# A change to a kernel

A Trainium2 kernel in raw Bass. Each change is traced through the code before it is run; then its result is given, and at the end why.

## The inputs

From the reference program:

~~~python
D_MODEL = 1024
BATCH = 1
SEQ = 256
DEPTH = 2
MIX_WIDTH = D_MODEL
A_HEADS = 8
A_HEAD_DIM = 64
IDX_HEADS = 8
IDX_DIM = 64
TOPK_MAX = 256
Q_BLOCK = 128
B_HEADS = 4
B_KEY_DIM = 64
B_VAL_DIM = 128
GATE_RANK = 16
GATE_TAU = 16.0
CHUNK = 64
D_FF = 2816
N_EXPERTS = 8
TOP_K_EXPERTS = 2
MOE_BLOCK = 256
N_DENSE = (DEPTH + 1) // 2
N_MOE = DEPTH // 2
DN_ALPHA = (2 * DEPTH) ** 0.25
DN_BETA = (8 * DEPTH) ** -0.25
NORM_EPS = 1e-5
A_Q_W = A_HEADS * A_HEAD_DIM
A_K_W = A_HEAD_DIM
A_V_W = A_HEAD_DIM
I_Q_W = IDX_HEADS * IDX_DIM
I_K_W = IDX_DIM
I_W_W = IDX_HEADS
B_Q_W = B_HEADS * B_KEY_DIM
B_K_W = B_HEADS * B_KEY_DIM
B_V_W = B_HEADS * B_VAL_DIM
B_G_W = B_HEADS * B_VAL_DIM
B_A_W = GATE_RANK
SEG_WIDTHS = (A_Q_W, A_K_W, A_V_W, I_Q_W, I_K_W, I_W_W, B_Q_W, B_K_W, B_V_W, B_G_W, B_A_W)
VALUE_SEGS = (2, 8)
PROJ_WIDTH = A_Q_W + A_K_W + A_V_W + I_Q_W + I_K_W + I_W_W + B_Q_W + B_K_W + B_V_W + B_G_W + B_A_W
kernel_name = 'hybrid_dsa_gla_deepnorm_moe'
def setup_inputs(seed: int = 0) -> dict:
    key = jax.random.key(seed)
    ks = jax.random.split(key, 20)
    f32 = jnp.float32
    nrm = lambda k, shape: jax.random.normal(k, shape, f32)
    col_scale = jnp.concatenate([
        jnp.full((w,), DN_BETA if i in VALUE_SEGS else 1.0, f32) for i, w in enumerate(SEG_WIDTHS)])
    return {
        'x': nrm(ks[0], (BATCH, SEQ, D_MODEL)),
        'c': nrm(ks[1], (BATCH, D_MODEL)),
        'w_in': nrm(ks[2], (DEPTH, D_MODEL, PROJ_WIDTH)) * (D_MODEL ** -0.5) * col_scale,
        'w_a2': nrm(ks[3], (DEPTH, GATE_RANK, B_HEADS * B_KEY_DIM)) * (GATE_RANK ** -0.5),
        'b_a': 0.1 * nrm(ks[4], (DEPTH, B_HEADS * B_KEY_DIM)),
        'gla_norm_g': 1.0 + 0.1 * nrm(ks[5], (DEPTH, B_VAL_DIM)),
        'w_out': nrm(ks[6], (DEPTH, MIX_WIDTH, D_MODEL)) * (MIX_WIDTH ** -0.5) * DN_BETA,
        'w_mod': nrm(ks[7], (DEPTH, D_MODEL, 6 * D_MODEL)) * (D_MODEL ** -0.5) * 0.1,
        'b_mod': 0.01 * nrm(ks[8], (DEPTH, 6 * D_MODEL)),
        'ln_g': 1.0 + 0.1 * nrm(ks[9], (DEPTH, 2, D_MODEL)),
        'ln_b': 0.02 * nrm(ks[10], (DEPTH, 2, D_MODEL)),
        'ffn_w_gate': nrm(ks[11], (N_DENSE, D_MODEL, D_FF)) * (D_MODEL ** -0.5),
        'ffn_w_up': nrm(ks[12], (N_DENSE, D_MODEL, D_FF)) * (D_MODEL ** -0.5),
        'ffn_w_down': nrm(ks[13], (N_DENSE, D_FF, D_MODEL)) * (D_FF ** -0.5) * DN_BETA,
        'w_router': nrm(ks[14], (N_MOE, D_MODEL, N_EXPERTS)) * (D_MODEL ** -0.5),
        'b_router': 0.01 * nrm(ks[15], (N_MOE, N_EXPERTS)),
        'moe_w_gate': nrm(ks[16], (N_MOE, N_EXPERTS, D_MODEL, D_FF)) * (D_MODEL ** -0.5),
        'moe_w_up': nrm(ks[17], (N_MOE, N_EXPERTS, D_MODEL, D_FF)) * (D_MODEL ** -0.5),
        'moe_w_down': nrm(ks[18], (N_MOE, N_EXPERTS, D_FF, D_MODEL)) * (D_FF ** -0.5) * DN_BETA,
    }
def setup_inputs(seed=0):
    import zlib
    import numpy as np
    out = dict(_drawn_inputs(seed))
    spreads = {}
    factors = {'b_a': 4.067, 'b_mod': 2.701, 'b_router': 21.744}
    for name, (base, spread) in spreads.items():
        noise = np.random.default_rng([zlib.crc32(name.encode()), seed]).standard_normal(out[name].shape)
        drawn = base * np.exp(spread * noise) if base else spread * noise
        out[name] = __import__('jax').numpy.asarray(drawn.astype(out[name].dtype))
    for name, factor in factors.items():
        out[name] = (out[name] * factor).astype(out[name].dtype)
    return out
~~~

## The kernel

This version passes the check below. Parts that the changes do not touch are left out, as marked.

~~~python
from contextlib import ExitStack
import concourse.bass as bass
from concourse import mybir
F32 = mybir.dt.float32
F32R = mybir.dt.float32r
I32 = mybir.dt.int32
ALU = mybir.AluOpType
ACT = mybir.ActivationFunctionType
AX = mybir.AxisListType
P = 128
D = 1024
KT = D // P
T = 256
# ... lines 14 to 45 left out
BLK = 32
NBLK = P // BLK
AQ, AK, AV, IQ, IK, IW, BQ, BK, BV, BG, BA = 0, 512, 576, 640, 1152, 1216, 1224, 1480, 1736, 2248, 2760
U_BQ, U_BA, U_BK, U_IQ0, U_IQ1, U_KEYS, U_AQ0, U_AQ1, U_BV0, U_BV1, U_BG0, U_BG1 = range(12)
W_IN_UNITS = [(BQ, 256), (BA - RANK, 2 * RANK), (BK, 256), (IQ, 256), (IQ + 256, 256), (IK, 72), (AQ, 256), (AQ + 256, 256),
              (BV, 256), (BV + 256, 256), (BG, 256), (BG + 256, 256)]
NIN = len(W_IN_UNITS)
W_OUT_ORDER = (0, 2, 1, 3)
NU = NIN + len(W_OUT_ORDER)
PLAIN = 2
NSPLIT = NU - PLAIN
KW = 200
MODS = [(0, 2), (0, 3), (0, 4), (1, 0), (1, 1), (1, 3), (1, 4), (0, 5), (1, 2), (1, 5)]
FIRST_MOD = 2
# ... lines 60 to 65 stand in the diff
X_AFTER = (9, 11)
HF0, HF1, YC0, YC1, X0 = range(5)
NROWBUF = X0 + 8
HF, YC = [HF0, HF1], [YC0, YC1]
ROW_BUF = (YC + YC + YC + HF + [YC0, X0 + 4, X0 + 2, X0 + 3] + HF + [X0 + i for i in range(8)] + HF
           + (HF + YC) * 10
           + YC + HF + [YC0, X0 + 6, X0 + 4, X0 + 5] + HF + [X0 + i for i in range(4)] + HF)
PT_BANK = (6, 7, 0, 1, 3, 0)
TOKEN_BANK = {1: ((1, 2), (4, 5)), 2: ((0, 1), (2, 3)), 3: ((1, 2), (0, 3))}
KT_ORDER = (4, 5, 6, 7, 0, 1, 2, 3)
YT_BANK, YT_PAIR = (6, 7, 0, 3), (2, 3, 0, 1)
HEAD_GROUPS = [(0, range(p, 8, 2), 128) for p in range(2)] + [(1, range(g + p, g + p + 4, 2), 256) for g in (0, 4) for p in range(2)]
NG = len(HEAD_GROUPS)
def hybrid_decoder(nc, x, c, w_in, w_a2, b_a, gla_norm_g, w_out, w_mod, b_mod, ln_g, ln_b,
# ... lines 80 to 82 left out
    with ctx:
        top = [16640]
        def place(name, shape, dt=F32, at=None):
            size = 4
            for n in shape[1:]:
                size *= n
            size = (size + 31) // 32 * 32
            if at is None:
                at = top[0]
                top[0] += size
            return nc.alloc_sbuf_tensor_at(name, shape, dt, offset=at)
        def sem(name):
            return ctx.enter_context(nc.semaphore(name))
        x_sb = place("x_sb", [P, TT, D])
# ... lines 97 to 103 left out
        ycat = place("ycat", [P, TT, D])
        rows_at = top[0]
        g_row = place("g_row", [P, D])
        lng_row = place("lng_row", [P, D])
        lnb_row = place("lnb_row", [P, D])
# ... lines 109 to 113 left out
        ones = place("ones", [P, T])
# ... lines 115 to 128 left out
        ln_mod = place("ln_mod", [P, 3, 2, KT], at=stage_at)
        c_act = place("c_act", [P, KT])
# ... lines 131 to 151 left out
        over = top[0]
        raw_g1 = place("raw_g1", [P, KT, FC])
        raw_u1 = place("raw_u1", [P, KT, FC])
        raw_d0 = place("raw_d0", [P, 2, D])
        raw_d1 = place("raw_d1", [P, 2, D])
        d_H = place("d_H", [P, 2, D], F32R)
        d_L = place("d_L", [P, 2, D], F32R)
# ... lines 159 to 161 left out
        d10_H = place("d10_H", [P, 2, D], F32R, at=over - 24 * 1024)
        d10_L = place("d10_L", [P, 2, D], F32R, at=over - 16 * 1024)
        hidT10_H = place("hidT10_H", [P, 2, 2, P], F32R, at=over + 24 * 1024)
        hidT10_L = place("hidT10_L", [P, 2, 2, P], F32R, at=over + 26 * 1024)
# ... lines 166 to 168 left out
        top[0] = over
# ... lines 170 to 199 left out
        pT1 = place("pT1", [P, 16, P], at=hfull_at)
# ... lines 201 to 212 left out
        mod_first = place("mod_first", [P, KT, 2 * D], at=over)
        top[0] = spare_at
        mod_acc = [place(f"mod_acc{i}", [P, D]) for i in range(2)]
        assert top[0] <= 229344, top[0]
        mod_row = [[place(f"mod_row{l}_{i}", [P, D], at=at) for i, at in enumerate(
            [hfull_at, hfull_at + 4096, ycat_at, ycat_at + 4096] + [over + (32 if l else 48) * 1024 + 4096 * j for j in range(4 if l else 8)]
            + [over + 56 * 1024, over + 60 * 1024, over + 64 * 1024] * l)]
            for l in range(DEPTH)]
        u_at = [over - 48 * 1024, over - 40 * 1024, over - 8 * 1024, hidT_at]
        uh_at = [over - 32 * 1024, over - 24 * 1024, over - 16 * 1024]
        u_raw = [place(f"u_raw{i}", [P, KT, UNITC], at=at) for i, at in enumerate(u_at)]
        u_low = [place(f"u_low{i}", [P, KT, UNITC], F32R, at=at) for i, at in enumerate(u_at)]
        u_high = [place(f"u_high{i}", [P, KT, UNITC], F32R, at=at) for i, at in enumerate(uh_at)]
        raw_at = [over + 8192 * i for i in (0, 1, 2, 3, 6, 7, 8, 9, -6, -5, -4, -3, -2, -1)]
        assert over + 80 * 1024 <= end
        raw_w = [place(f"raw_w{i}", [P, 2, WMAX], at=raw_at[i]) for i in range(NRAW)]
        one_P = place("one_P", [P, TT, 2, SLOTS], F32R, at=over + 40 * 1024)
        heT = [place(f"heT{i}", [P, GROUPS, 8, 32], at=hidT_at + 3072 * i) for i in range(2)]
        he = place("he", [P, GROUPS, 256], at=hidT_at + 8192)
        xg = place("xg", [P, 2, KT, SLOTS], at=hTH_at)
        y_sum = place("y_sum", [P, D], at=hTL_at)
        last_G = place("last_G", [P, TT, GROUPS, P], at=hTL_at)
# ... lines 235 to 240 stand in the diff
        xL0 = place("xL0", [P, D], F32R, at=over + 36 * 1024)
        xL1 = place("xL1", [P, D], F32R, at=hfull_at + 4096)
        xH, xL = [xH0, xH1], [xL0, xL1]
        XB, XB_ORDER = ((4, 5), (6, 3)), ((0, 0), (1, 0), (1, 1), (0, 1))
        yH = place("yH", [P, D], F32R, at=hfull_at)
        yL = place("yL", [P, D], F32R, at=spare_at + 4096)
        gate3_row = mod_acc[0]
        bank = [ctx.enter_context(nc.psum_tensor(f"bank{i}", [P, 512], F32)) for i in range(8)]
        s = {}
        for name in """const c_ld x_ld stage_ld stage2_ld small_ld rows_ld wa2_ld pads stageT cols_rd cact mod_sum ik row_rd mod_ps modT x_ln xT_ps hfull hT_H hT_L
            brow_ld gn_ld wH wL proj evac idx_ps relu idxacc dve_chain act_chain pool_chain z_ps az decay
            qe ke kx_e kfac_rd gla_in hfull_a lnm wo at_ps at_sb at_msk o_ps ssq rms lg_ps lg_sb nmax pexp pt_ps pt_sb pv_ps ycat
# ... lines 253 to 259 stand in the diff
        w_ld = [sem(f"s_w_ld{i}") for i in range(4)]
        f_ld = {k: [sem(f"s_f_ld_{k}{i}") for i in range(3)] for k in "gud"}
        m_ld = [sem(f"s_m_ld{i}") for i in range(NRAW)]
        block = ctx.enter_context(nc.Block())
        def step_rows(q):
            n = ROWS_DENSE + sum(ROWS_AT_STEP[:q])
            return range(n, n + ROWS_AT_STEP[q])
        def row_landed(n):
            return 16 + 16 * sum(ROW_BUF[i] == ROW_BUF[n] for i in range(n + 1))
        def row_before(n):
            return max((i for i in range(n) if ROW_BUF[i] == ROW_BUF[n]), default=None)
        def gate_up_in(q):
            if q == 2:
                return gu_in1[:, :, 0:FC], gu_in1[:, :, FC:2 * FC]
            b = (q + 1) % 2
# ... lines 275 to 303 left out
        def _(sp):
            for i, (a, k) in enumerate(FIRST_ROWS):
                sp.dma_start(mod_first[:, k, a * D:(a + 1) * D], w_mod[0, k * P:(k + 1) * P, a * D:(a + 1) * D]).then_inc(mod_ld[i], 16)
# ... lines 307 to 311 left out
            def load_mod_rows(*rows):
                for n in rows:
                    m, l, a, k = MOD_ROWS[n]
                    mix = int(n >= ROWS_MIX1)
                    before = row_before(n)
                    if before is not None:
                        sp.wait_ge(s["row_rd"], before + 1)
                    if n == 0:
                        sp.wait_ge(s["mod_ps"], 1)
                    if n in (6, 66):
                        sp.wait_ge(s["proj"], mix * NU + U_KEYS + 1)
                    if n in (12, 72):
                        sp.wait_ge(s["pv_ps"], 2 * mix + 2)
                    if n in (9, 69):
                        sp.wait_ge(s["at_ps"], 3 * mix + 3)
                    if n == 14:
                        sp.wait_ge(s["pv_ps"], 2)
# ... lines 329 to 336 left out
                    sp.dma_start(mod_row[mix][ROW_BUF[n]][:], w_mod[l, k * P:(k + 1) * P, a * D:(a + 1) * D])\
                        .then_inc(row_ld[ROW_BUF[n]], 16)
            def unit_load(l, u):
# ... lines 340 to 348 left out
                for src, at in unit_parts(l, u):
                    sp.dma_start(u_raw[u % 4][:, :, at:at + src.shape[-1]], src.rearrange("(k p) f -> p k f", p=P))\
                        .then_inc(w_ld[u % 4], 16)
            rows_after_unit = ({3: (0, 1), 4: (2, 3), 5: (4, 5), 8: (6, 7), 9: (8, 9, 10, 11), 15: (12, 13)},
                               {5: (64, 65), 8: (66, 67), 9: (68, 69, 70, 71), 15: (72, 73)})
            def mixer_loads(l):
                for u in range(NU):
                    unit_load(l, u)
                    load_mod_rows(*rows_after_unit[l].get(u, ()))
            mixer_loads(0)
            def dense_gu(q):
                if q == 0:
                    sp.wait_ge(s["yT_L"], 4)
                elif q == 1:
# ... lines 363 to 368 stand in the diff
                f = slice(q * FC, (q + 1) * FC)
                g_in, u_in = gate_up_in(q)
                sp.dma_start(g_in, ffn_w_gate[0, :, f].rearrange("(k p) f -> p k f", p=P)).then_inc(f_ld["g"][2 if q == 2 else b], 16)
                sp.dma_start(u_in, ffn_w_up[0, :, f].rearrange("(k p) f -> p k f", p=P)).then_inc(f_ld["u"][2 if q == 2 else b], 16)
            load_mod_rows(*range(14, ROWS_DENSE))
            dense_gu(0)
            dense_gu(1)
            for q in range(STEPS):
                if 1 <= q < STEPS - 1:
                    dense_gu(q + 1)
                if q >= 2:
                    sp.wait_ge(s["f_dL"], 2 * (q - 1))
                sp.dma_start(raw_d[q % 2][:], ffn_w_down[0, q * FC:(q + 1) * FC, :].rearrange("(k p) f -> p k f", p=P))\
                    .then_inc(f_ld["d"][q % 2], 16)
                load_mod_rows(*step_rows(q))
            mixer_loads(1)
            load_mod_rows(*range(74, len(MOD_ROWS)))
            mg, mu, md = moe_w_gate[0], moe_w_up[0], moe_w_down[0]
            sp.wait_ge(s["yT_L"], 8)
            def slot_free(pr, n):
                if not isinstance(pr, int) or pr or n >= NRAW - FIRST:
                    sp.wait_ge(s["m_used"], pr * PER_PAIR + FIRST + n - NRAW + 1 + FREE)
# ... lines 391 to 406 left out
            def expert_loads(e, pr, par, following):
                n = par * PER_EXPERT
                for cc in (1, 2, 3):
                    if cc < 3:
                        load_gate_up(e, pr, n + GU_AT[cc], cc)
                    elif following is not None:
                        load_gate_up(following, pr, n + GU_AT[cc], 0)
                    load_down(e, pr, n + DOWN_AT[cc - 1] - (KT if cc == 3 and following is None else 0), cc - 1)
# ... lines 415 to 436 left out
        def _(pool):
            n = [0]
            def link(ins):
                n[0] += 1
                ins.then_inc(s["pool_chain"], 1)
                pool.wait_ge(s["pool_chain"], n[0])
# ... lines 443 to 450 left out
            link(pool.memset(ones[:], 1.0))
            pool.affine_select(out=upper[:], in_=ones[:, 0:P], compare_op=ALU.is_gt, fill=0.0, base=0,
                               pattern=[[1, P]], channel_multiplier=-1)
            pool.affine_select(out=upper_eq[:], in_=ones[:, 0:P], compare_op=ALU.is_ge, fill=0.0, base=0,
# ... lines 455 to 464 left out
            pool.memset(tick[:, 0:1], 0.0).then_inc(s["m_used"], FREE)
# ... lines 466 to 468 left out
            def load_rows(ph):
                l, k = ph // 2, ph % 2
                pool.dma_start(lng_row[:], ln_g[l, k:k + 1, :].broadcast_to([P, D])).then_inc(s["rows_ld"], 16)
                pool.dma_start(lnb_row[:], ln_b[l, k:k + 1, :].broadcast_to([P, D])).then_inc(s["rows_ld"], 16)
            def norm_power(ph):
                for t in range(TT):
                    pool.wait_ge(s["mv"], ph * TT + t + 1)
                    link(pool.tensor_scalar(veps[:, t:t + 1], mv[:, t, 1:2], EPS, None, ALU.add))
                    rows = pool.tensor_tensor(rstd[:, t:t + 1], veps[:, t:t + 1], half_neg[:, 0:1], ALU.pow)
# ... lines 478 to 481 left out
            def gate_bias(l, a, row):
                pool.dma_start(row[:], b_mod[l:l + 1, a * D:(a + 1) * D].broadcast_to([P, D])).then_inc(s["brow_ld"], 16)
            def mixer(l):
                link(pool.memset(wa2[:], 0.0))
                for q in range(4):
                    pool.dma_start(wa2[BLK * q + RANK:BLK * (q + 1), :], w_a2[l]).then_inc(s["wa2_ld"], 16)
                pool.memset(qfP[:], 0.0)
                pool.memset(qxP[:], 0.0).then_inc(s["pads"], 1)
                if l:
                    pool.wait_ge(s["x_ln"], 4)
                load_rows(2 * l)
                pool.dma_start(gnorm[:], gla_norm_g[l:l + 1, :].broadcast_to([P, B_DV])).then_inc(s["gn_ld"], 16)
                for t in range(TT):
                    pool.wait_ge(s["ssq"], l * TT + t + 1)
                    link(pool.tensor_scalar(rms[:, t, :], ssq[:, t, :], 1.0 / B_DV, EPS, ALU.mult, ALU.add))
                    pool.tensor_tensor(rms[:, t, :], rms[:, t, :], half_neg[:, 4:8], ALU.pow).then_inc(s["rms"], 1)
# ... lines 498 to 503 stand in the diff
            load_rows(1)
            norm_power(1)
            gate_bias(1, 2, g_row)
            mixer(1)
            pool.wait_ge(s["mod_ps"], 10)
            gate_bias(1, 5, gate3_row)
            norm_power(2)
            pool.wait_ge(s["x_ln"], 6)
            pool.wait_ge(s["xsplitL"], 2)
            pool.memset(ycat[:], 0.0).then_inc(s["m_acc"], 4)
            pool.wait_ge(s["m_end"], 1)
            load_rows(3)
            norm_power(3)
        @block.scalar
        def _(act):
            A = nc.scalar.activation
            n = [0]
            def link(ins):
                n[0] += 1
                ins.then_inc(s["act_chain"], 1)
                act.wait_ge(s["act_chain"], n[0])
            act.wait_ge(s["c_ld"], 16)
            A(c_act[:], c_col[:], ACT.Silu).then_inc(s["cact"], 1)
# ... lines 527 to 614 left out
            def mixer(l):
# ... lines 616 to 662 left out
                act.wait_ge(s["row_rd"], 68 if l else 8)
# ... lines 664 to 723 left out
            def silu_chunk(pr, par, cc):
                E, w = pr * 2 + par, HALF[cc % 3]
                act.wait_ge(s["m_used"], pr * PER_PAIR + (FIRST + par * PER_EXPERT + GU_AT[cc] + KT if cc else KT) + FREE)
                if not isinstance(E, int) or E or cc:
                    act.wait_ge(s["m_tH"], E * 9 + 3 * cc)
                for g in range(GROUPS):
                    A(he[:, g, 0:w].rearrange("s (j b c) -> s j b c", b=2, c=32),
                      bank[g][:, 0:w].rearrange("s (j c b) -> s j b c", b=2, c=32), ACT.Silu).then_inc(s["m_silu"], 1)
# ... lines 732 to 735 left out
            def expert_rows(E, pr, n):
                act.wait_ge(s["m_used"], pr * PER_PAIR + FIRST + n + FREE)
                for g in range(GROUPS):
                    for h in range(2):
                        last = A(y_sum[32 * g:32 * g + 32, h * 512:h * 512 + 512], bank[3 + g][64 * h:64 * h + 32, :], ACT.Copy)
                    last.then_inc(s["m_y0"], 1)
                act.wait_ge(s["m_y1"], E + 1)
                for h in range(2):
                    cc = slice(h * 512, h * 512 + 512)
                    A(yH[0:SLOTS, cc], y_sum[0:SLOTS, cc], ACT.Copy).then_inc(s["m_yH"], 1)
            def slots_of_tokens(E):
                act.wait_ge(s["m_st"], E + 1)
                A(one_S[0:SLOTS, :], bank[7][0:SLOTS, 0:T], ACT.Copy).then_inc(s["m_S"], 1)
# ... lines 749 to 780 left out
            act.wait_ge(s["m_st"], n_last * 2 + 3)
            A(last_S[:, 0:2, :], bank[6][:].rearrange("p (g t) -> p g t", g=2), ACT.Copy)
            A(last_S[:, 2, :], bank[7][:, 0:T], ACT.Copy).then_inc(s["m_S"], 1)
        @block.tensor
        def _(pe):
            mm = nc.tensor.matmul
            def mm4(out_ap, lhsT, rhs, start, stop):
                for q in range(4):
                    p = slice(32 * q, 32 * q + 32)
                    last = mm(out_ap[p], lhsT[:, p], rhs, start=start, stop=stop)
                return last
# ... lines 792 to 802 left out
                    for i in range(4):
                        kt = 4 * b + i
                        last = nc.tensor.transpose(bank[TOKEN_BANK[ph][t][b]][:, i * P:(i + 1) * P],
                                                   ycat[:, t, kt * P:(kt + 1) * P], ident[:])
                    last.then_inc(s["xT_ps"], 1)
            def token_tile(ph, t, kt):
                if kt < 4:
                    pe.wait_ge(s["hfull"], ph * KT + 4 * t + kt + 1)
                else:
                    pe.wait_ge(s["hfull_a"], (ph - 1) * KT + 4 * t + kt - 3)
            def gate_sum(m, banks):
                for h, b in enumerate(banks):
                    last = mm(bank[b][:], ones[:, 0:P], mod_acc[m % 2][:, h * 512:(h + 1) * 512], start=True, stop=True)
                last.then_inc(s["mod_ps"], 1)
# ... lines 817 to 825 stand in the diff
            pe.wait_ge(s["cols_rd"], 1)
            pe.wait_ge(s["stage2_ld"], 32)
            nc.tensor.transpose(bank[7][:, 0:P], stage2[:], ident[:]).then_inc(s["stageT"], 1)
            pe.wait_ge(s["x_ld"], 32)
            transposed_tokens(x_sb, "xT_ps")
            pe.wait_ge(s["mod_sum"], 2)
            sum_chunk(ycat[:, 0, :], bank[6][:, 0:KT]).then_inc(s["mod_ps"], 1)
            def project(l, u, between=None):
                b = bank[4 + u % 2]
                if u < PLAIN:
                    pe.wait_ge(w_ld[u % 4], unit_landed(l, u))
                    if l and u == U_BQ:
                        for t in range(TT):
                            tok = slice(t * P, (t + 1) * P)
# ... lines 840 to 873 left out
                else:
# ... lines 875 to 879 left out
                    if u == U_KEYS:
                        for t in range(TT):
                            for kt in range(KT):
                                last = mm4(b[:, T + t * 72:T + (t + 1) * 72], hfull[:, kt, t * P:(t + 1) * P], W[:, kt, P:KW],
# ... lines 884 to 921 left out
            def mixer(l):
# ... lines 923 to 936 left out
                for tb in range(2):
                    o = bank[6 + tb][:].rearrange("p (h t) -> p h t", h=4)
                    for pr in range(2):
                        for j in range(NBLK):
                            q0 = j * BLK
                            last = mm4(o[:, 2 * pr:2 * pr + 2, q0:q0 + BLK], kfac[:, pr, tb, j, :],
# ... lines 943 to 976 left out
                for h in range(A_HEADS):
                    last = mm4(bank[2][:, h * 64:(h + 1) * 64], pT0[:, h, :], av[:, 0, :], start=True, stop=True)
                last.then_inc(s["pv_ps"], 1)
# ... lines 980 to 989 left out
                for h in range(A_HEADS):
# ... lines 991 to 993 left out
                    mm4(bank[1][:, e], pT1[:, 2 * h, :], av[:, 0, :], start=True, stop=False)
                    last = mm4(bank[1][:, e], pT1[:, 2 * h + 1, :], av[:, 1, :], start=False, stop=True)
                last.then_inc(s["pv_ps"], 1)
                for i in range(4):
                    if i % 2 == 0:
                        pe.wait_ge(s["ycat"], 2 * l + 1 + i // 2)
                    mixed_transposes(i)
                for part in (range(4, 8), range(0, 4)):
                    pe.wait_ge(s["yT_L"], 4 * l + (2 if part[0] else 4))
                    for i in range(2):
                        project_out(l, i, part)
                pe.wait_ge(s["row_rd"], 72 if l else 8)
                gate_sum(10 if l else 2, (1, 2))
                for t in range(TT):
                    for i in (2, 3):
                        project_out(l, i, range(4, 8), (t,))
                        project_out(l, i, range(0, 4), (t,))
# ... lines 1011 to 1017 stand in the diff
            def gate_up(b, sH, sL, buf):
                for kt in range(KT):
                    last = mm3(b[:], sH(kt), sL(kt), gu_H[buf][:, kt, :], gu_L[buf][:, kt, :], kt == 0, kt == KT - 1)
                return last
            def hidden_transposes(t, b):
                for j in range(2):
                    last = nc.tensor.transpose(b[:, j * P:(j + 1) * P], hid[:, t, j * P:(j + 1) * P], ident[:])
                return last
            def down(t, j, y, first, last_of_all):
                hH, hL, dH, dL = (hidT10_H, hidT10_L, d10_H, d10_L) if last_of_all is not None else (hidT_H, hidT_L, d_H, d_L)
                for h in range(2):
                    cc = slice(h * 512, (h + 1) * 512)
                    last = mm3(y[h][:], hH[:, t, j, :], hL[:, t, j, :], dH[:, j, cc], dL[:, j, cc], first, bool(last_of_all))
                return last
# ... lines 1032 to 1045 left out
            for q in range(STEPS):
# ... lines 1047 to 1070 left out
                if q < STEPS - 1:
                    pe.wait_ge(s["f_hid"], 2 * q + 1)
                    if q in MOD_AT_STEP:
                        m = MOD_AT_STEP[q]
                        pe.wait_ge(s["row_rd"], (m - 1) * KT)
                        pe.wait_ge(s["f_tL"], 2 * q)
                        sum_chunk(mod_acc[m % 2], bank[4][:, T:T + KT]).then_inc(s["mod_ps"], 1)
# ... lines 1078 to 1082 left out
            for t in range(2):
# ... lines 1084 to 1087 left out
                if t == 0:
# ... lines 1089 to 1091 left out
                    pe.wait_ge(s["row_rd"], ROWS_MIX1)
# ... lines 1093 to 1107 left out
            for t in range(TT):
                for kt in KT_ORDER:
                    token_tile(3, t, kt)
                    last = mm4(bank[(7, 5)[t]][:, 0:NE], hfull[:, kt, t * P:(t + 1) * P], wr[:, kt, :],
# ... lines 1112 to 1121 left out
            mm4(bank[7][:, 16:24], upper[:], sel[:, 0, :], start=True, stop=True)
            mm4(bank[7][:, 24:32], ones[:, 0:P], sel[:, 0, :], start=True, stop=False)
            mm4(bank[7][:, 24:32], upper[:], sel[:, 1, :], start=False, stop=True)
            mm4(bank[7][:, 32:40], ones[:, 0:P], sel[:, 0, :], start=True, stop=False)
            mm4(bank[7][:, 32:40], ones[:, 0:P], sel[:, 1, :], start=False, stop=True).then_inc(s["rank_ps"], 1)
# ... lines 1127 to 1134 left out
            def scatter(i, b):
# ... lines 1136 to 1138 left out
                mm(bank[b][:], one_S[0:SLOTS, tok], yL[0:SLOTS, cc], start=False, stop=True).then_inc(s["m_sc"], 1)
            def gate_up_tile(pr, n, k, c, i, ends=False):
# ... lines 1141 to 1147 left out
                last.then_inc(s["m_used"], 1)
            def down_pairs(E, pr, par, n, c, pairing, ends):
                pe.wait_ge(s["m_tH"], E * 9 + 3 * c + 3)
                for a in range(TILES[c] // 2):
                    if pairing:
                        if a == 0:
                            pe.wait_ge(s["m_acc"], E * 4 + 8)
# ... lines 1155 to 1165 left out
                    last.then_inc(s["m_used"], 1)
            def slot_transposes(E):
                pe.wait_ge(s["m_oS"], E + 1)
                for t in range(TT):
                    last = nc.tensor.transpose(bank[7][0:SLOTS, t * P:(t + 1) * P], one_G[:, t, :], ident[:])
                last.then_inc(s["m_st"], 1)
# ... lines 1172 to 1183 left out
            def pe_expert(pr, par, final, ends):
                E = pr * 2 + par
                for cc in (1, 2, 3):
                    if cc < 3 or not ends:
                        if cc == 3 and par:
                            pe.wait_ge(s["xg"], pr * 4 + 8)
                        pe.wait_ge(s["m_hid"], E * 9 + 3 * cc)
                        for k in range(KT):
                            gate_up_tile(pr, par * PER_EXPERT + GU_AT[cc] + k, k, cc % 3, par if cc < 3 else 1 - par, ends)
                            if cc == 1 and k == 1:
                                pe.wait_ge(s["m_acc"], E * 4 + 4)
                                slot_transposes(E)
                            if cc == 1 and k == 4:
                                pe.wait_ge(s["m_S"], E + 1)
                                pe.wait_ge(s["m_yL"], E * 2 + 2)
                                scatter(0, 6)
                                scatter(1, 7)
                            if cc == 2 and k == 2:
                                pe.wait_ge(s["m_acc"], E * 4 + 6)
# ... lines 1203 to 1205 left out
                    if cc == 3 and ends:
                        pe.wait_ge(s["m_acc"], E * 4 + 8)
                        pe.wait_ge(s["m_oS"], E + 2)
# ... lines 1209 to 1211 left out
                        last.then_inc(s["m_st"], 1)
# ... lines 1213 to 1219 left out
            pe.wait_ge(s["m_S"], n_done + 1)
            for t in range(TT):
                for g in range(GROUPS):
                    if t == 0:
                        pe.wait_ge(s["m_y1"], n_done + g + 1)
                    for h in range(2):
# ... lines 1226 to 1228 left out
                        if g == GROUPS - 1:
                            last.then_inc(s["m_sc"], 1)
        @block.vector
        def _(dve):
            V = nc.vector
            n = [0]
            def link(ins):
                n[0] += 1
                ins.then_inc(s["dve_chain"], 1)
                dve.wait_ge(s["dve_chain"], n[0])
            def conditioning(l, a, o):
                c0 = 48 * l + 8 * a
                return V.scalar_tensor_tensor(out=modT[:, c0:c0 + 8], in0=o, scalar=0.0 if a % 3 == 0 else 1.0,
                                              in1=cols[:, c0:c0 + 8], op0=ALU.add, op1=ALU.add)
            dve.wait_ge(s["cact"], 1)
            before = [0, 0]
            for i, (a, k) in enumerate(FIRST_ROWS):
                dve.wait_ge(mod_ld[i], 16)
                w, acc = mod_first[:, k, a * D:(a + 1) * D], ycat[:, a, :]
                if k == 0:
                    last = V.tensor_scalar(acc, w, c_act[:, 0:1], None, ALU.mult)
                else:
                    dve.wait_ge(s["dve_chain"], before[a])
                    last = V.scalar_tensor_tensor(out=acc, in0=w, scalar=c_act[:, k:k + 1], in1=acc,
                                                  op0=ALU.mult, op1=ALU.add)
# ... lines 1254 to 1263 left out
            dve.wait_ge(s["mod_ps"], 1)
# ... lines 1265 to 1268 left out
            def gate_apply(m, banks, row):
                dve.wait_ge(s["mod_ps"], m)
                dve.wait_ge(s["brow_ld"], 16 * (GATES[m] + 1))
                for h, b in enumerate(banks):
                    cc = slice(h * 512, (h + 1) * 512)
                    last = V.scalar_tensor_tensor(out=row[:, cc], in0=bank[b][:], scalar=1.0, in1=row[:, cc],
                                                  op0=ALU.add, op1=ALU.add)
                last.then_inc(s["modT"], 1)
            def modulate_first():
                for kt in range(KT):
                    dve.wait_ge(s["xT_ps"], kt // 2 + 1)
                    V.tensor_scalar(hfull[:, kt, :], bank[kt // 2][:, (kt % 2) * T:(kt % 2 + 1) * T],
                                    modT[:, 8 + kt:9 + kt], modT[:, kt:kt + 1], ALU.mult, ALU.add).then_inc(s["hfull"], 1)
            def modulate(ph, t):
                dve.wait_ge(s["xT_ps"], 4 * ph + 2 * t + 2)
                b = bank[TOKEN_BANK[ph][t][0]]
                for kt in range(4):
                    V.tensor_scalar(hfull[:, kt, t * P:(t + 1) * P], b[:, kt * P:(kt + 1) * P], ln_mod[:, ph - 1, 0, kt:kt + 1],
                                    ln_mod[:, ph - 1, 1, kt:kt + 1], ALU.mult, ALU.add).then_inc(s["hfull"], 1)
            def norm_and_modulation(ph):
                base = 48 * ((ph + 1) // 2) + 24 * ((ph + 1) % 2)
                sc = modT[:, base + 8:base + 16]
                V.tensor_tensor(ln_mod[:, ph, 0, :], ln_cols[:, 8 * ph:8 * ph + 8], sc, ALU.mult)
                link(V.tensor_tensor(ln_mod[:, ph, 1, :], ln_cols[:, 32 + 8 * ph:40 + 8 * ph], sc, ALU.mult))
                V.tensor_tensor(ln_mod[:, ph, 1, :], ln_mod[:, ph, 1, :], modT[:, base:base + 8], ALU.add).then_inc(s["lnm"], 1)
                dve.wait_ge(s["lnm"], ph + 1)
            def low_of_tokens(ph):
                for i, h in enumerate((1, 0) if ph else (0, 1)):
                    k = slice(4 * h, 4 * h + 4)
                    dve.wait_ge(s["hT_H"], 2 * ph + i + 1)
                    V.tensor_tensor(hT_L[:, k, :], hfull[:, k, :], hT_H[:, k, :].bitcast(F32), ALU.subtract)\
                        .then_inc(s["hT_L"], 1)
            def condition_rows(rows):
                for n in rows:
                    m, l, a, k = MOD_ROWS[n]
# ... lines 1304 to 1318 stand in the diff
                if u == U_KEYS:
                    V.tensor_tensor(L[:, :, 0:P], src[:, :, 0:P], H[:, :, 0:P].bitcast(F32), ALU.subtract).then_inc(s["wL"], 1)
                else:
                    V.tensor_tensor(L[:], src[:], H[:].bitcast(F32), ALU.subtract).then_inc(s["wL"], 1)
            def layer_norm(ph, terms):
                dve.wait_ge(s["modT"], (2, 9, 10)[ph])
                dve.wait_ge(s["rows_ld"], 32 * (ph + 1))
                if ph:
                    norm_and_modulation(ph)
                for t in range(TT):
                    terms(t)
                    link(V.scalar_tensor_tensor(out=ycat[:, t, :], in0=x_sb[:, t, :], scalar=ALPHA, in1=ycat[:, t, :],
                                                op0=ALU.mult, op1=ALU.add))
                    for h in range(2):
                        last = V.bn_stats(stats[:, t, h, :], ycat[:, t, h * 512:(h + 1) * 512])
                    link(last)
                    V.bn_aggr(mv[:, t, :], stats[:, t]).then_inc(s["mv"], 1)
                    if ph == 0 and t == 0:
                        dve.wait_ge(s["mod_ps"], 4)
# ... lines 1338 to 1346 left out
            def norm_out(ph):
                for t in range(TT):
                    dve.wait_ge(s["x_n"], TT * ph + t + 1)
                    link(V.tensor_tensor(x_sb[:, t, :], ycat[:, t, :], lng_row[:], ALU.mult))
                    V.tensor_tensor(x_sb[:, t, :], x_sb[:, t, :], lnb_row[:], ALU.add).then_inc(s["x_ln"], 1)
            def indexer(l):
                for k, (t, heads, keys) in enumerate(HEAD_GROUPS):
                    dve.wait_ge(s["relu"], l * NG + k + 1)
                    for i, h in enumerate(heads):
# ... lines 1356 to 1358 left out
                        else:
                            last = V.scalar_tensor_tensor(out=score[t][:], in0=src, scalar=iw[:, t, h:h + 1],
                                                          in1=score[t][:], op0=ALU.mult, op1=ALU.add)
# ... lines 1362 to 1365 left out
                for t in range(TT):
                    last = V.tensor_tensor(score[t][:], score[t][:], ahead[:, P:T] if t == 0 else ahead[:], ALU.add)
                link(last)
            def select(t, halfway=None):
# ... lines 1370 to 1375 left out
                link(V.tensor_tensor(dsel[t][:], score[t][:], dist[:, P:T] if t == 0 else dist[:], ALU.add))
            def decay(l):
                dve.wait_ge(s["z_ps"], l + 1)
                dve.wait_ge(s["az"], l + 1)
                for pr in range(2):
                    last = V.tensor_scalar(dec1[:, pr, :], bank[6][:, pr * T:(pr + 1) * T],
                                           cols[:, 104 + 2 * l + pr:105 + 2 * l + pr], 0.0, ALU.add, ALU.min)
# ... lines 1383 to 1385 left out
                for pr in range(2):
                    last = V.tensor_tensor_scan(bT[:, pr, :], ones[:], dec1[:, pr, :], 0.0, ALU.mult, ALU.add)
# ... lines 1388 to 1415 left out
            def logits(l, groups):
                for k in groups:
                    t, heads, keys = HEAD_GROUPS[k]
                    dve.wait_ge(s["lg_ps"], l * NG + k + 1)
                    for i, h in enumerate(heads):
                        last = V.scalar_tensor_tensor(out=prob[t][:, h, :], in0=dsel[t][:], scalar=2.0 ** -(h + 1),
                                                      in1=bank[k % 4][:, i * keys:(i + 1) * keys],
                                                      op0=ALU.mult, op1=ALU.add)
# ... lines 1424 to 1433 left out
            def attended(l, t, b):
                dve.wait_ge(s["pv_ps"], l * TT + t + 1)
# ... lines 1436 to 1446 left out
            def mixer(l):
# ... lines 1448 to 1458 left out
                else:
                    condition_rows(range(0, 2))
                low_unit(l, U_IQ1)
                if l == 0:
                    condition_rows(range(2, 4))
# ... lines 1464 to 1469 left out
                condition_rows(range(64, 66) if l else range(4, 6))
# ... lines 1471 to 1479 left out
                condition_rows(range(66, 69) if l else range(6, 9))
# ... lines 1481 to 1485 left out
                dve.wait_ge(s["evac"], l * NIN + NIN)
                for t in range(TT):
                    last = V.tensor_tensor(ycat[:, t, 512:1024], ycat[:, t, 512:1024], sbg[:, t, :], ALU.mult)
                last.then_inc(s["ycat"], 1)
                attended(l, 1, 1).then_inc(s["ycat"], 1)
                for i, b in enumerate(YT_BANK):
                    dve.wait_ge(s["yT_H"], 4 * l + i + 1)
                    k = slice(2 * YT_PAIR[i], 2 * YT_PAIR[i] + 2)
                    V.tensor_tensor(hT_L[:, k, :], bank[b][:].rearrange("p (a t) -> p a t", a=2),
                                    hT_H[:, k, :].bitcast(F32), ALU.subtract).then_inc(s["yT_L"], 1)
                    if i == 1:
                        low_unit(l, NIN + 1)
                condition_rows(range(69, 72) if l else range(9, 12))
                low_unit(l, NIN + 2)
# ... lines 1500 to 1506 stand in the diff
                def terms(t):
                    for h in range(2):
                        dve.wait_ge(s["proj" if t else "wo"], l * NU + NIN + 3 + h if t else 2 * l + 1 + h)
                        cc = slice(h * 512, (h + 1) * 512)
                        last = V.tensor_tensor(ycat[:, t, cc], bank[4 + 2 * t + h][:], g_row[:, cc], ALU.mult)
                    link(last)
                layer_norm(ph, terms)
            mixer(0)
            def dense_low_gu(q):
                b = (q + 1) % 2
                for i in range(2):
                    cc = slice(i * FC, (i + 1) * FC)
                    dve.wait_ge(s["f_guH"], 2 * q + i - 1)
                    V.tensor_tensor(gu_L[b][:, :, cc], gate_up_in(q)[i], gu_H[b][:, :, cc].bitcast(F32), ALU.subtract)\
# ... lines 1521 to 1528 left out
            for q in range(STEPS):
# ... lines 1530 to 1548 left out
                condition_rows(step_rows(q))
# ... lines 1550 to 1574 left out
            for t in range(TT):
                last = V.tensor_tensor(lg[:, t, :], bank[(7, 5)[t]][:, 0:NE], br_row[:], ALU.add)
# ... lines 1577 to 1585 left out
            link(V.scalar_tensor_tensor(out=lg2[:], in0=oh1[:], scalar=FILL, in1=lg[:], op0=ALU.mult, op1=ALU.add))
            first_highest(lg2, v2[:, 1, :], oh2)
            V.tensor_tensor(sel[:], oh1[:], oh2[:], ALU.add).then_inc(s["sel"], 1)
# ... lines 1589 to 1597 left out
            link(V.tensor_scalar(rank[:], bank[7][:, 16:32].rearrange("p (t e) -> p t e", t=2), 1.0, None, ALU.add))
            link(V.tensor_tensor(rank_m[:], rank[:], sel[:], ALU.mult))
            link(V.memset(rank_tab[:], -1.0))
            V.tensor_scalar(rank_tab[:, :, 1:1 + NE], rank_m[:], -1.0, None, ALU.add)
            for p in range(1, PASSES):
                last = V.tensor_scalar(rank_tab[:, :, 1 + p * NE:1 + (p + 1) * NE], rank_m[:], -1.0 - p * SLOTS, None, ALU.add)
# ... lines 1604 to 1618 left out
            link(V.tensor_scalar(npass_f[:, 1:2], npass_f[:, 0:1], float(SLOTS), 1.0, ALU.is_gt, ALU.add))
            for p in range(2, PASSES):
                link(V.tensor_scalar(npass_f[:, 2:3], npass_f[:, 0:1], float(p * SLOTS), None, ALU.is_gt))
                link(V.tensor_tensor(npass_f[:, 1:2], npass_f[:, 1:2], npass_f[:, 2:3], ALU.add))
            link(V.tensor_scalar(npass_f[:, 2:3], npass_f[:, 1:2], NE / 2.0, -1.0, ALU.mult, ALU.add))
            V.tensor_copy(npass_i[:], npass_f[:, 1:3]).then_inc(s["npass"], 1)
            dve.wait_ge(s["expd"], 1)
            link(V.tensor_scalar(v2[:, 4, :], v2[:, 3, :], 1.0, None, ALU.add))
# ... lines 1627 to 1631 left out
            for p in range(PASSES):
                last = V.tensor_tensor(gate_tab[:, :, 1 + p * NE:1 + (p + 1) * NE], gate[:], tmp[:], ALU.add)
            norm_out(2)
            def hidden_chunk(pr, par, cc):
                E, w = pr * 2 + par, HALF[cc % 3]
                def blocks(g):
                    dve.wait_ge(s["m_hid"], E * 9 + 3 * cc + (g + 1))
                    V.transpose(heT[(par + cc) % 2][:, g, 0:w // 32, :].rearrange("s n c -> s (n c)"), he[:, g, 0:w]).then_inc(s["m_tH"], 1)
                for g in range(GROUPS):
                    dve.wait_ge(s["m_silu"], E * 9 + 3 * cc + g + 1)
                    h = he[:, g, 0:w].rearrange("s (j b c) -> s j b c", b=2, c=32)
                    V.tensor_tensor(h, h, bank[g][:, w:2 * w].rearrange("s (j c b) -> s j b c", b=2, c=32), ALU.mult).then_inc(s["m_hid"], 1)
# ... lines 1644 to 1646 left out
            def expert_rows(E):
                for g in range(GROUPS):
                    dve.wait_ge(s["m_y0"], E * GROUPS + (g + 1))
                    for h in range(2):
                        a = y_sum[32 * g:32 * g + 32, h * 512:h * 512 + 512]
                        last = V.tensor_tensor(a, a, bank[3 + g][64 * h + 32:64 * h + 64, :], ALU.add)
                last.then_inc(s["m_y1"], 1)
                for h in range(2):
                    dve.wait_ge(s["m_yH"], E * 2 + (h + 1))
                    cc = slice(h * 512, (h + 1) * 512)
                    V.tensor_tensor(yL[0:SLOTS, cc], y_sum[0:SLOTS, cc], yH[0:SLOTS, cc].bitcast(F32), ALU.subtract)\
                        .then_inc(s["m_yL"], 1)
            def accumulate(E, quarters, banks):
                for i, b in zip(quarters, banks):
                    t, h = i // 2, i % 2
                    a = ycat[:, t, h * 512:(h + 1) * 512]
                    dve.wait_ge(s["m_sc"], E * 4 + (i + 1))
                    if i == 0:
                        dve.wait_ge(s["m_acc"], E * 4 + 4)
                    V.scalar_tensor_tensor(out=a, in0=bank[b][:], scalar=gate_tab[:, t, bass.ds(E, 1)],
                                           in1=a, op0=ALU.mult, op1=ALU.add).then_inc(s["m_acc"], 1)
            hidden_chunk(0, 0, 0)
            def dve_expert(pr, par, final, ends):
                E = pr * 2 + par
                one_hot(E, "m_oS")
# ... lines 1672 to 1687 left out
            V.memset(tick[:, 6:7], 0.0).then_inc(s["m_end"], 1)
# ... lines 1689 to 1694 left out
            last.then_inc(s["m_oS"], 1)
            dve.wait_ge(s["m_acc"], n_done * 4 + 4)
            for t in range(TT):
                link(V.tensor_tensor(ycat[:, t, :], ycat[:, t, :], gate3_row[:], ALU.mult))
                link(V.scalar_tensor_tensor(out=ycat[:, t, :], in0=x_sb[:, t, :], scalar=ALPHA, in1=ycat[:, t, :],
                                            op0=ALU.mult, op1=ALU.add))
            dve.wait_ge(s["g3"], 2)
            dve.wait_ge(s["m_used"], n_last * PER_PAIR + FIRST + PER_PAIR - KT + FREE)
            for g in range(GROUPS):
                V.tensor_tensor(y_last[:, g, :], bank[3 + g][:], gate3_half[:], ALU.mult).then_inc(s["m_y1"], 1)
            for t in range(TT):
                accumulate(n_done, (2 * t, 2 * t + 1), ((6, 7), (0, 1))[t])
                dve.wait_ge(s["m_acc"], n_done * 4 + 6 + 2 * t)
# ... lines 1708 to 1717 left out
            for t in range(TT):
                dve.wait_ge(s["rstd"], 3 * TT + t + 1)
                V.scalar_tensor_tensor(out=x_sb[:, t, :], in0=x_sb[:, t, :], scalar=rstd[:, t:t + 1], in1=lnb_row[:],
                                       op0=ALU.mult, op1=ALU.add).then_inc(s["x_ln"], 1)
_INS = ["x", "c", "w_in", "w_a2", "b_a", "gla_norm_g", "w_out", "w_mod", "b_mod", "ln_g", "ln_b",
        "ffn_w_gate", "ffn_w_up", "ffn_w_down", "w_router", "b_router", "moe_w_gate", "moe_w_up", "moe_w_down"]
_OUTS = [((1, T, D), "float32")]
# ... lines 1725 to 1739 left out
~~~

## The check

Each version is built for the chip and then run in the instruction-level simulator with its race detector on. The run must end, and the outputs must be finite and agree with the reference within bounds. A version can fail by a data race, a semaphore race, a deadlock, NaN or inf, wrong values, a read of memory that it has not written, or a refusal by the build. The simulator fills memory that was never written with NaN and refuses most reads of bytes that still belong to an earlier tile.

## Change 1, to the kernel above

~~~diff
--- before.py
+++ after.py
@@ -60,6 +60,7 @@
 GATES = {2: 0, 9: 1, 10: 2, 11: 3}
 MOD_ROWS = [(m + FIRST_MOD, l, a, k) for m, (l, a) in enumerate(MODS) for k in range(KT)]
 ROWS_DENSE, ROWS_MIX1 = 24, 64
+POOL_ROWS = range(16, 20)
 ROWS_AT_STEP = (0, 5, 5, 5, 5, 4, 4, 4, 4, 4, 0)
 MOD_AT_STEP = {3: 5, 5: 6, 6: 7, 8: 8}
 FIRST_ROWS = [(1, k) for k in range(4)] + [(a, k + 4 * a) for k in range(4) for a in (1, 0)] + [(0, k) for k in range(4, 8)]
@@ -235,6 +236,7 @@
         gate3_half = place("gate3_half", [P, 512], at=hTL_at + 4096)
         last_S = place("last_S", [P, GROUPS, T], at=hTH_at)
         y_last = place("y_last", [P, GROUPS, 512], at=hfull_at)
+        pool_acc = place("pool_acc", [P, D], at=over + 40 * 1024)
         score, dsel, prob, relu = [score0, score1], [dsel0, dsel1], [prob0, prob1], [relu_a, relu_b]
         xH0 = place("xH0", [P, D], F32R, at=rows_at)
         xH1 = place("xH1", [P, D], F32R, at=over + 32 * 1024)
@@ -253,7 +255,7 @@
             yT_ps yT_H yT_L mv rstd x_n g3 stored
             f_guH f_guL f_gu f_silu f_hid f_t f_tH f_tL f_dH f_dL f_d
             rt_ps lg8 expd sel rank_ps npass lg_rd xb_ps xsplit xsplitL G xg_ps xg
-            m_used m_silu m_hid m_tH m_oS m_st m_S m_sc m_acc m_y0 m_y1 m_yH m_yL m_end""".split():
+            m_used m_silu m_hid m_tH m_oS m_st m_S m_sc m_acc m_y0 m_y1 m_yH m_yL m_end pool_rd""".split():
             s[name] = sem("s_" + name)
         row_ld = [sem(f"s_row_ld{i}") for i in range(NROWBUF)]
         mod_ld = row_ld + [sem(f"s_mod_ld{i}") for i in range(NROWBUF, len(FIRST_ROWS))]
@@ -363,6 +365,7 @@
                     sp.wait_ge(s["proj"], NU)
                 elif q == 2:
                     sp.wait_ge(s["row_rd"], 22)
+                    sp.wait_ge(s["mod_ps"], 4)
                 else:
                     sp.wait_ge(s["f_guL"], 2 * (q - 2))
                 b = (q + 1) % 2
@@ -498,6 +501,18 @@
             pool.wait_ge(s["mod_sum"], 2)
             gate_bias(0, 2, g_row)
             mixer(0)
+            pool.wait_ge(s["pv_ps"], 2)
+            for n in POOL_ROWS:
+                m, l, a, k = MOD_ROWS[n]
+                row = mod_row[0][ROW_BUF[n]]
+                pool.wait_ge(row_ld[ROW_BUF[n]], row_landed(n))
+                if k == 0:
+                    last = pool.tensor_scalar(pool_acc[:], row[:], c_act[:, 0:1], None, ALU.mult)
+                else:
+                    pool.wait_ge(s["pool_rd"], k)
+                    last = pool.scalar_tensor_tensor(out=pool_acc[:], in0=row[:], scalar=c_act[:, k:k + 1], in1=pool_acc[:],
+                                                     op0=ALU.mult, op1=ALU.add)
+                last.then_inc(s["pool_rd"], 1)
             norm_power(0)
             gate_bias(0, 5, g_row)
             pool.wait_ge(s["x_ln"], 2)
@@ -817,9 +832,11 @@
             pe.wait_ge(s["const"], 1)
             pe.wait_ge(s["stage_ld"], 32)
             nc.tensor.transpose(bank[7][:, 0:P], stage[:], ident[:]).then_inc(s["stageT"], 1)
-            def sum_chunk(acc, o):
+            def sum_chunk(acc, o, more=None):
                 for k in range(KT):
-                    last = mm4(o[:, k:k + 1], acc[:, k * P:(k + 1) * P], ones[:, 0:1], start=True, stop=True)
+                    last = mm4(o[:, k:k + 1], acc[:, k * P:(k + 1) * P], ones[:, 0:1], start=True, stop=more is None)
+                    if more is not None:
+                        last = mm4(o[:, k:k + 1], more[:, k * P:(k + 1) * P], ones[:, 0:1], start=False, stop=True)
                 return last
             pe.wait_ge(s["mod_sum"], 1)
             sum_chunk(ycat[:, 1, :], bank[6][:, KT:2 * KT])
@@ -1011,7 +1028,9 @@
                         if l == 0 and i == 2 + t:
                             m = i + 1
                             pe.wait_ge(s["row_rd"], (m - 1) * KT)
-                            sum_chunk(mod_acc[m % 2], bank[3 * t][:, 0:KT]).then_inc(s["mod_ps"], 1)
+                            if t:
+                                pe.wait_ge(s["pool_rd"], len(POOL_ROWS))
+                            sum_chunk(mod_acc[m % 2], bank[3 * t][:, 0:KT], pool_acc if t else None).then_inc(s["mod_ps"], 1)
                         elif l and t and i == 2:
                             pe.wait_ge(s["row_rd"], len(MOD_ROWS))
                             gate_sum(11, (0, 3))
@@ -1304,15 +1323,15 @@
                     row, acc = mod_row[int(n >= ROWS_MIX1)][ROW_BUF[n]], mod_acc[m % 2][:]
                     dve.wait_ge(row_ld[ROW_BUF[n]], row_landed(n))
                     if n:
-                        dve.wait_ge(s["row_rd"], n)
-                    if k == 0:
+                        dve.wait_ge(s["row_rd"], n if n - 1 not in POOL_ROWS else POOL_ROWS[0])
+                    if k == 0 or n - 1 in POOL_ROWS:
                         if m >= 4:
                             dve.wait_ge(s["mod_ps"], m - 2)
-                        last = V.tensor_scalar(acc, row[:], c_act[:, 0:1], None, ALU.mult)
+                        last = V.tensor_scalar(acc, row[:], c_act[:, k:k + 1], None, ALU.mult)
                     else:
                         last = V.scalar_tensor_tensor(out=acc, in0=row[:], scalar=c_act[:, k:k + 1], in1=acc,
                                                       op0=ALU.mult, op1=ALU.add)
-                    last.then_inc(s["row_rd"], 1)
+                    last.then_inc(s["row_rd"], 1 + len(POOL_ROWS) if n - 1 in POOL_ROWS else 1)
             def low_unit(l, u):
                 dve.wait_ge(s["wH"], l * NSPLIT + u - PLAIN + 1)
                 H, L, src = u_high[(u - PLAIN) % 3], u_low[u % 4], u_raw[u % 4]
@@ -1500,7 +1519,7 @@
                 condition_rows(range(72, 76) if l else range(12, 16))
                 gate_apply(10 if l else 2, (1, 2), g_row)
                 low_unit(l, NIN + 3)
-                condition_rows(range(76, 80) if l else range(16, 24))
+                condition_rows(range(76, 80) if l else range(20, 24))
                 if l == 0:
                     dve.wait_ge(s["mod_ps"], 3)
                     conditioning(0, 3, bank[0][:, 0:KT]).then_inc(s["modT"], 1)
~~~

### Trace

1. Hunks in order.
 - `POOL_ROWS = range(16, 20)` names four rows.
 - `pool_acc` is [P, D] F32, 4096 bytes at over+40K.
 - Semaphore `pool_rd` is added.
 - SP's `dense_gu(2)` gains `sp.wait_ge(s["mod_ps"], 4)`.
 - Pool, between `mixer(0)` and `norm_power(0)`, waits `pv_ps` 2 and conditions rows 16..19 into `pool_acc`.
 - `sum_chunk` takes `more`, a second matmul per column.
 - The m=4 call passes `pool_acc` and waits `pool_rd` 4; it writes bank 3.
 - `condition_rows` changes its wait, its start test, its scalar column and its increment.
 - The DVE range 16..23 becomes 20..23.

2. Row indices. `MOD_ROWS[n]` has m = n//8 + 2 and k = n%8. Rows 16..23 are m=4, with k 0..7. Pool takes k=0..3. DVE takes k=4..7 into `mod_acc[0]`.
 - Pool's first trip, n=16: `tensor_scalar(pool_acc, row, c_act[:, 0:1])`.
 - n=17 waits `pool_rd` 1 and uses column 1.
 - n=19 waits `pool_rd` 3, uses column 3 and makes it 4.
 - DVE's n=20: n-1=19 is in the range, so it starts afresh with `c_act[:, k:k + 1]`, k=4. Then 21, 22 and 23 accumulate.
 All eight terms appear once. For every other start k is 0, so that scalar is unchanged.

3. `row_rd` values. After row 15 it is 16. Row 20 waits for `POOL_ROWS[0]` = 16 and adds 1+4, giving 21. Row 21 waits 21, row 23 ends at 24, and row 24 waits 24. The test `n - 1 in POOL_ROWS` would also hold for 17..19, but no printed DVE range contains those now. PE's m=4 wait is (4-1)*8 = 24, which is met. The counts agree.

4. Does the jump to 21 let someone overwrite rows 16..19 while Pool still reads them? From `ROW_BUF`, rows 14..21 sit in X0..X0+7, so rows 16..19 are X0+2..X0+5. In `mod_row[0]` those are over+56K..72K. The next users of these buffer numbers are rows 70, 71, 76 and 77, in the second mixer. Rows 24..63 use only HF and YC. So `row_before` is no hazard inside layer 0. A remaining overwriter is `dense_gu(2)`, guarded by `row_rd` 22, a value that no longer speaks for Pool. The new `mod_ps` 4 does: PE increments it only after `pe.wait_ge(s["pool_rd"], len(POOL_ROWS))`. That closes gu_in1 wherever it lies. The rest of the dense stage's activity on hidden states follows `rstd`, which Pool produces in `norm_power(0)` behind its rows.

5. Pool's row arrival. Row 16 in X0+2: the initial load gives 16, row 10 gives 32 and row 16 gives 48; `row_landed(16)` = 16 + 2*16 = 48. Row 19 in X0+5 has no earlier use, so 32. Could a later increment of the same semaphore meet Pool's wait? Rows 70 and 71 are issued in `mixer_loads(1)`, long after SP passed `mod_ps` 4, which implies Pool finished. No.

6. `pool_acc`'s bytes. With FC = 256, from `over`: raw_g1 8K, raw_u1 8K, raw_d0 8K, raw_d1 8K, d_H 8K at +32K, d_L at +40K..48K. So `pool_acc` shares d_L's first half.
 - Before: `mod_first` (64K at `over`) covered it. DVE read that before `mod_sum` 2, and Pool waits `mod_sum` 2 ahead of `gate_bias(0, 2, g_row)`.
 - After: d_L's split is counted by `f_dL` in the dense steps; its instruction is left out. If DVE issues it like the other low parts, it follows `layer_norm(0)`, which has `dve.wait_ge(s["mod_ps"], 4)`, after PE's read.
 - Much later: `mod_row[1]` X0+2 (over+32K+8K), `raw_w` and `one_P`, all behind second-mixer progress.

7. Mixer tiles at over+40K. Lines 170 to 199, which lay out the mixer from `over`, are left out. Pool writes after `pv_ps` 2, meaning PE has finished the second token tile's attention product. SP uses the same condition at n == 14 for its first buffer at over+48K, but that says nothing directly about +40K. A tile whose read by DVE nothing orders before Pool's write would race if it stood there. The places of the mixer tiles are not printed, so this stays open as a risk without evidence.

8. Operands on Pool. `row`, `c_act` and `pool_acc` are all SBUF, so the Trainium skill's PSUM page, which bars GpSimd from PSUM, is respected. The page on the GPSIMD engine warns that consecutive Pool instructions are no barrier between cores; here each next step waits on `pool_rd`, incremented by the preceding instruction. `c_act` was written by ACT under `cact`; DVE waited for that before the work that leads to `mod_sum` 2, on which Pool waits. Nothing of these is unwritten. The Trainium skill does not say that GpSimd lacks the fused scalar-tensor-tensor form.

9. PSUM accumulation. Column k: `mm4` with start=True, stop=False over four 32-partition quadrants, then `mm4` on `more` with start=False, stop=True on the same column. The Trainium skill's PSUM page states that a start clears bits for bank and quadrant, not data. For k=0 the first call sets column 0's bits in all four quadrants and the second adds. k=1's start clears bits, but column 0 is already complete and keeps its data. k=7 ends likewise. No other group's partial sum is open in bank 3 inside this call, since PE runs the calls back to back. Other callers have `more` None, so stop=True as before.

10. Cycles. PE at t=1 waits for Pool. Pool waits `ssq` 2, `pv_ps` 2 and rows 16..19. SP loads those in `load_mod_rows(*range(14, ROWS_DENSE))`, before any dense load, on `row_rd` 11, 12 and 10 and `pv_ps` 2; lines 329 to 336 are left out. `pv_ps` 2 precedes PE's new wait. DVE's row 20 waits `mod_ps` 2, produced by m=2's gate sum, without Pool. `dense_gu(2)` on SP comes after all those row loads. `norm_power(0)` waits `mv`, behind DVE's row 23, and comes after Pool's rows; DVE's rows 20..23 need nothing from Pool's new work. No ring.

11. `mod_acc[0]`: row 20 overwrites m=2's sum after `mod_ps` 2, as `m >= 4` demands. Row 24 is m=5, `mod_acc[1]`, behind `mod_ps` 3. Both hold.

12. Weighing. No printed line yields a fault. The riskiest new access is Pool's write of `pool_acc` over mixer bytes, only partly visible: `pool.wait_ge(s["pv_ps"], 2)` covers its start, and `dve.wait_ge(s["mod_ps"], 4)` should cover its end. If a fault exists, a data race there is likeliest, with a refused Pool operand behind it. The forecast is a pass.

Verdict before the run: it passes the check (chance of passing: 78 in 100).

### Result

The version was refused by the build.

~~~text
ValueError: I-2436: Engine Pool is invalid for TensorScalarPtr instruction. Must be DVE. A scalar_tensor_tensor runs only on the Vector engine (DVE), and the compiler refuses the program. Use nc.vector.scalar_tensor_tensor
  line 1756, in kernel: hybrid_decoder(nc, *args)
  line 439, in hybrid_decoder: @block.gpsimd
  line 513, in _: last = pool.scalar_tensor_tensor(out=pool_acc[:], in0=row[:], scalar=c_act[:, k:k + 1], in1=pool_acc[:],
~~~

## Trying a fix

The build refuses line 513, `last = pool.scalar_tensor_tensor(...)`: it lowers to TensorScalarPtr, which must run on DVE, and Pool was given. Change 1 added this call in the `else` branch, first reached at n=17, k=1. A repair must form row times `c_act` column k and add it to `pool_acc` with Pool instructions; moving the rows back to DVE would undo the change. The product can replace the row, which only Pool reads, and `link` makes the add wait for it. The loop hides a second slip: `for n in POOL_ROWS` rebinds the list `n = [0]` that `link` indexes, so `n[0] += 1` fails on an int, here or in `norm_power(0)`. The loop variable needs another name. No other printed Pool line calls `scalar_tensor_tensor`.

~~~diff
--- before.py
+++ after.py
@@ -503,14 +503,14 @@
             mixer(0)
             pool.wait_ge(s["pv_ps"], 2)
-            for n in POOL_ROWS:
-                m, l, a, k = MOD_ROWS[n]
-                row = mod_row[0][ROW_BUF[n]]
-                pool.wait_ge(row_ld[ROW_BUF[n]], row_landed(n))
+            for r in POOL_ROWS:
+                m, l, a, k = MOD_ROWS[r]
+                row = mod_row[0][ROW_BUF[r]]
+                pool.wait_ge(row_ld[ROW_BUF[r]], row_landed(r))
                 if k == 0:
                     last = pool.tensor_scalar(pool_acc[:], row[:], c_act[:, 0:1], None, ALU.mult)
                 else:
                     pool.wait_ge(s["pool_rd"], k)
-                    last = pool.scalar_tensor_tensor(out=pool_acc[:], in0=row[:], scalar=c_act[:, k:k + 1], in1=pool_acc[:],
-                                                     op0=ALU.mult, op1=ALU.add)
+                    link(pool.tensor_scalar(row[:], row[:], c_act[:, k:k + 1], None, ALU.mult))
+                    last = pool.tensor_tensor(pool_acc[:], pool_acc[:], row[:], ALU.add)
                 last.then_inc(s["pool_rd"], 1)
             norm_power(0)
~~~

Both replacement forms already stand on Pool in the kernel, and `link` again finds its list. It orders product before add, while the wait on `pool_rd` k orders successive adds, whose four counts stay. The in-place write follows the row's load, and `dense_gu(2)` still waits for `mod_ps` 4 behind it. No bytes are added. The main risk is a race the refusal hid: `pool_acc` may overlap a mixer tile from left-out lines that DVE still reads. Chance of passing: 70 in 100.

The patched version passed the check.

The pass confirms that the split product and sum build on Pool and agree with the reference; the patched version was not run on a chip. The patch cures both faults and keeps rows 16 to 19 on Pool, giving up only the fused form. No run tested the rename alone. The forecast's "already stand on Pool in the kernel" is loose for the product: its `c_act` scalar form comes from change 1's first row. The feared overlap was a guess at left-out lines.

## Why change 1 failed

The deciding rule is the message's: a builder belongs to certain engines, and the fused form only to DVE. Before the change, DVE conditioned all these rows through `V`, and Pool had no such call.

The second rule is Python's: a name assigned by a loop in a function is the same one that its nested helper reads. Had the fused call been accepted, the failing version would have met that error at the `link` call in `norm_power(0)` (not run).

On a chip. The build refuses this version, so no program exists and nothing reaches a chip.

The trace in hindsight. Step 8 went wrong. It checked memories, core ordering and prior writes for Pool's operands, then took the lack of a known prohibition for permission to issue the fused form there. The printed code gave cause for doubt: outside this change, every printed `scalar_tensor_tensor` is issued by `V`, and Pool's printed compute calls are `memset`, `affine_select`, `tensor_scalar` and `tensor_tensor`. Step 12 kept "a refused Pool operand" only as a lesser risk, and its "No printed line yields a fault" was false, since the rebinding of `n` stands in printed lines.

No step visited the name `n`. Step 2 ran the loop by hand for its rows, but never compared `for n in POOL_ROWS` with `n = [0]` some sixty lines above in the same function, nor with the `link` call that follows in `norm_power(0)`.

The index, semaphore and buffer counts of steps 2 to 5 recount correctly. Step 6 wrongly lists `raw_w` among the later users of `pool_acc`'s bytes: the multipliers in `raw_at` skip 4 and 5, so its slots, spaced 8192 bytes apart, leave over+32K to over+48K alone. That slip does not affect the verdict. The race that steps 7 and 12 feared rests on the placement and start wait of `pool_acc`; the patched version keeps both and passed the check.

To carry over. When work moves from DVE to Pool, check every instruction form against what that engine is known to accept, treating a form never seen there as open. Check also that a new loop variable does not rebind a name that a nested helper, such as `link`, still uses.
